# Two-layer hybrid linear-attention model with dense FFN and eight-expert MoE

A Trainium2 kernel in raw Bass, and a series of changes to it. Each change is traced through the code, then its result is given.

The tensor engine runs a fixed list of jobs through four rotating PSUM banks: each job after the first four waits on its bank's `bank_free` count, every job raises `mm_done`, and the scalar or Vector engine that reads the bank releases it. Layer 0 ends in a dense feed-forward block and layer 1 in a router, after which padding brings the job count to `MOE_BASE`, a multiple of four. The sync, tensor, scalar and Vector engines then run `Fori(0, N_EXP)` over eight experts with 44 jobs each: 42 real ones over 14 steps (f, t), and two pads. In a step the scalar engine applies Silu into `fs[t]`, the Vector engine multiplies into `fg[t]`, the tensor engine transposes it, the scalar engine copies it to `fgT[t]`, and mdown accumulates into `facc_ps`. The semaphores esilu_ready, eg_ready, egT_ready and edown_done order these stages, and three of them start with a head start of NT = 2.

## The inputs

The reference program's inputs, by name, type and shape:

~~~text
x: float32 [1, 256, 1024]
c: float32 [1, 1024]
w_ada: float32 [2, 1024, 6144]
b_ada: float32 [2, 6144]
g_mix: float32 [2, 1024]
g_ffn: float32 [2, 1024]
g_final: float32 [1024]
w_in: float32 [2, 1024, 5152]
conv_a: float32 [2, 4, 1536]
a_log: float32 [2, 4]
dt_bias: float32 [2, 4]
norm_a: float32 [2, 128]
conv_b: float32 [2, 4, 512]
b_i: float32 [2, 4]
b_f: float32 [2, 4]
norm_b: float32 [2, 128]
w_gla2: float32 [2, 16, 256]
b_gla: float32 [2, 256]
norm_c: float32 [2, 128]
w_br: float32 [2, 3, 512, 1024]
w_mg: float32 [2, 3, 1024, 1024]
b_mg: float32 [2, 3, 1024]
w_o: float32 [2, 1024, 1024]
w1_d: float32 [1, 1024, 2816]
w3_d: float32 [1, 1024, 2816]
w2_d: float32 [1, 2816, 1024]
w_router: float32 [1, 1024, 8]
b_router: float32 [1, 8]
w1_e: float32 [1, 8, 1024, 3584]
w3_e: float32 [1, 8, 1024, 3584]
w2_e: float32 [1, 8, 3584, 1024]
~~~

## The kernel

This version passes the check below. Parts that the changes do not touch are left out, as marked.

~~~python
from contextlib import ExitStack
import numpy as np
import concourse.bass as bass
from concourse import mybir
F32 = mybir.dt.float32
U32 = mybir.dt.uint32
ACT = mybir.ActivationFunctionType
ALU = mybir.AluOpType
X = mybir.AxisListType.X
P = 128
D = 1024
KD = D // P
SEQ = 256
NT = SEQ // P
L = 64
NCH = SEQ // L
H = 4
DEPTH = 2
W512 = 512
NEG = -1.0e30
EPS = 1e-6
D_FF = 2816
N_EXP = 8
D_FFE = 3584
RING = 7
NBANK = 4
QA, ZA = 0, 1536
AB = 2048
QB, VB, OB = 2056, 2568, 3080
IF = 3592
QC, VC, ZC = 3600, 4112, 4624
GC = 5136
LN_DKA = float(-0.5 * np.log(128.0))
LN_DKB = float(-0.5 * np.log(64.0))
# ... lines 35 to 48 left out
def ffn_widths(dff):
    return [W512] * (dff // W512) + ([dff % W512] if dff % W512 else [])
def job_plan(l):
    j = [("cols", l)]
# ... lines 53 to 61 left out
    for lev in range(1, 6):
        for t in range(NT):
            j += [("X", l, lev, t)]
        for t in range(NT):
            j += ([("Y", l, lev, t)] if lev < 5 else []) + [("YT", l, lev, t)]
    for t in range(NT):
        j += [("U", l, t), ("WT", l, t)]
# ... lines 69 to 87 left out
def ffn_jobs(widths):
    j, last = [], None
    for f in range(len(widths)):
        for t in range(NT):
            j += [("w1", f, t), ("w3", f, t)]
            if last is not None:
                j += [("gT", *last)]
            last = (f, t)
    return j + [("gT", *last)]
def hybrid_kernel(nc, x, c, w_ada, b_ada, g_mix, g_ffn, g_final, w_in, conv_a, a_log, dt_bias, norm_a,
                  conv_b, b_i, b_f, norm_b, w_gla2, b_gla, norm_c, w_br, w_mg, b_mg, w_o,
                  w1_d, w3_d, w2_d, w_router, b_router, w1_e, w3_e, w2_e, out):
    with ExitStack() as ctx:
        sems = {}
        def S(name):
            if name not in sems:
                sems[name] = ctx.enter_context(nc.semaphore(name))
            return sems[name]
        def sb(name, shape, dt=F32):
            return ctx.enter_context(nc.sbuf_tensor(name, shape, dt))
# ... lines 108 to 137 left out
        WORK = 25650
        work = sb("work", [P, WORK])
        used = [0]
        def wk(n, *shape):
            a = used[0]
            used[0] += n
            assert used[0] <= WORK, used
            v = work[:, a:a + n]
            if len(shape) == 2:
                return v.rearrange("p (a b) -> p a b", b=shape[1])
            if len(shape) == 3:
                return v.rearrange("p (a b c) -> p a b c", b=shape[1], c=shape[2])
            return v
# ... lines 151 to 159 left out
        LT = wk(NT * 512, NT, 512)
        AT = wk(NT * 512, NT, 512)
        WB = wk(NT * 512, NT, 512)
        AC = wk(NT * 512, NT, 512)
        Dm = wk(NT * 512, NT, 512)
        DT = wk(NT * 512, NT, 512)
        LB = wk(NT * 512, NT, 512)
        XB = wk(NT * 512, NT, 512)
# ... lines 168 to 170 left out
        UU = wk(NT * 512, NT, 512)
        wT = wk(NT * 512, NT, 512)
        SA = wk(512)
        SB = wk(2 * 129, 2, 129)
        SC = wk(2 * 128, 2, 128)
# ... lines 176 to 197 left out
        RAW, AB_, EX, LG, SP, CUM, TOT = 0, 1, 2, 3, 4, 5, 6
        Z1, Z2, BJ, ZE, AJ = (7, 0), (7, 4), (7, 8), (7, 12), (8, 0)
        def sc(kind, a=0, n=16):
            return scal[:, kind, :, a:a + n]
        def at(where, t=None, n=4):
            k, a = where
            return scal[:, k, :, a:a + n] if t is None else scal[:, k, t, a:a + n]
        CM, MX, MP, MN = (8, 4), (8, 8), (9, 0), (9, 4)
        EZ1, EZ2, EZE, BETA = (10, 0), (10, 4), (10, 8), (9, 8)
        SI, THR, KWS, NZ = (11, 0), (11, 4), (11, 8), (11, 12)
# ... lines 208 to 217 left out
        banks = [ctx.enter_context(nc.psum_tensor(f"bank{i}", [P, 512], F32)) for i in range(8)]
# ... lines 219 to 224 left out
        JOB = {k: i for i, k in enumerate(order)}
        moe_jobs = ffn_jobs(ffn_widths(D_FFE))
        while len(moe_jobs) % NBANK:
            moe_jobs.append(("pad",))
        MJOB = {k: i for i, k in enumerate(moe_jobs)}
        MOE_BASE = len(order)
        while MOE_BASE % NBANK:
            MOE_BASE += 1
        PAD0 = MOE_BASE - len(order)
        def rows(n, o=1):
            return n
        def bc3(ap, n):
            return ap.rearrange("p (a o) -> p a o", o=1).broadcast_to([ap.shape[0], ap.shape[1], n])
        def rep(ap, n):
            return ap.rearrange("p (o w) -> p o w", o=1).broadcast_to([ap.shape[0], n, ap.shape[1]])
        def h4(ap, w=128):
            return ap.rearrange("p (h d) -> p h d", d=w)
# ... lines 242 to 247 left out
            def slab(src, width=W512, kt=4):
                nonlocal n
                if n >= RING:
                    sp.wait_ge(S("slab_used"), n - RING + 1)
                sp.dma_start(ring[:, n % RING, 0:kt, 0:width],
                             src.rearrange("(k p) n -> p k n", p=P)).then_inc(S(f"slab{n % RING}"), 16)
                n += 1
            def rows4(w, k, col, width=W512):
                return w[k * 512:(k + 1) * 512, col:col + width]
# ... lines 257 to 296 left out
            def bcast(dst, src_row):
                return pool.dma_start(dst, src_row)
            pool.dma_start(crow[:], c[0].rearrange("(k p) -> k p", p=P)).then_inc(S("c_landed"), 16)
            k = [0]
            def chain(ins):
                k[0] += 1
                ins.then_inc(S("pool_chain"), 1)
                pool.wait_ge(S("pool_chain"), k[0])
# ... lines 305 to 353 left out
                def small(dst, src):
                    pool.dma_start(dst, src).then_inc(S("small_landed"), 16)
# ... lines 356 to 389 left out
        SMALLS = 21 * 16
        @block.tensor
        def _(pe):
            nj = [0]
            ns = [0]
            lows = [0]
            def begin(key):
                i = nj[0]
                assert order[i] == key, (order[i], key)
                if i >= NBANK:
                    pe.wait_ge(S(f"bank_free{i % NBANK}"), i // NBANK)
                return banks[i % NBANK]
            def end(ins):
                nj[0] += 1
                ins.then_inc(S("mm_done"), 1)
            def slab_at(i):
                pe.wait_ge(S(f"slab{i % RING}"), 16 * (i // RING + 1))
                return ring[:, i % RING]
            def take():
                ns[0] += 1
                return slab_at(ns[0] - 1)
            def mm(o, a, b, start, stop, **kw):
                return pe.matmul(o, a, b, start=start, stop=stop, skip_group_check=True, **kw)
            def T(o, a):
                n = a.shape[0]
                return pe.transpose(o, a, ident[0:n, 0:n])
            def project_cols(key, slabs, fts, release):
                o = begin(key)
                for i, ft in enumerate(fts):
                    for k in range(KD):
                        ins = mm(o[:, i * SEQ:(i + 1) * SEQ], slabs[k // 4][:, k % 4, ft * P:(ft + 1) * P], hT[:, k, :],
                                 k == 0, k == KD - 1)
                end(ins)
            def over_d(o, act_t, slabs, wd=W512):
                for k in range(KD):
                    ins = mm(o[:, 0:wd], act_t[:, k, :], slabs[k // 4][:, k % 4, 0:wd], k == 0, k == KD - 1)
                return ins
            def mods(l, pieces):
                for piece in pieces:
                    for hf in range(2):
                        s = [take(), take()]
                        o = begin(("mod", l, piece, hf))
                        for k in range(KD):
                            ins = mm(o[:], cact[:, k:k + 1].broadcast_to([P, P]), s[k // 4][:, k % 4, :],
                                     k == 0, k == KD - 1)
                        end(ins)
                        release(2)
            pending = []
            def release(n):
                pending.append((nj[0], n))
                if len(pending) > 1:
                    flush()
            def flush():
                upto, n = pending.pop(0)
                pe.wait_ge(S("mm_done"), upto)
                pe.sem_inc(S("slab_used"), n)
            def transposes(key, src_of, n=4):
                o = begin(key)
                for i in range(n):
                    ins = T(o[:, i * P:(i + 1) * P], src_of(i))
                end(ins)
# ... lines 451 to 454 left out
            for l in range(DEPTH):
# ... lines 456 to 461 left out
                def make_hT(which):
                    pe.wait_ge(S("h_ready"), (2 * l + which + 1) * NT)
                    for t in range(NT):
                        for q in range(2):
                            transposes(("hT", l, which, t, q), lambda i: h[:, t, (4 * q + i) * P:(4 * q + i + 1) * P])
                    pe.wait_ge(S("hT_ready"), (2 * l + which + 1) * 4)
# ... lines 468 to 505 left out
                def row_matrix(key, where, mask, t):
                    o = begin(key)
                    if mask is not None:
                        for hh in range(H):
                            mm(o[:, hh * P:(hh + 1) * P], ident[:], mask[:], hh == 0, False)
                    for hh in range(H):
                        ins = mm(o[:, hh * P:(hh + 1) * P],
                                 scal[:, where[0], t, where[1] + hh:where[1] + hh + 1].broadcast_to([P, P]),
                                 ident[:], mask is None and hh == 0, hh == H - 1)
                    end(ins)
                def scores(key, kk, qq):
                    o = begin(key)
                    for hh in range(H):
                        ins = mm(o[:, hh * P:(hh + 1) * P], kk(hh), qq(hh), hh == 0, hh == H - 1)
                    end(ins)
                def by_halves(key, lhs, rhs, rw=slice(0, P)):
                    o = begin(key)
                    for i in range(2):
                        for hh in (i, i + 2):
                            ins = mm(o[rw, hh * P:(hh + 1) * P], lhs(hh), rhs(hh), True, True)
                        if i == 0:
                            ins.then_inc(S("low_half"), 1)
                            lows[0] += 1
                            pe.wait_ge(S("low_half"), lows[0])
                    end(ins)
# ... lines 531 to 654 left out
                if l == 0:
                    widths = ffn_widths(D_FF)
                    last = None
                    def turn(f, t):
                        pe.wait_ge(S("g_ready"), f * NT + t + 1)
                        o = begin(("ffn", l, "gT", f, t))
                        for i in range(widths[f] // P):
                            ins = T(o[:, i * P:(i + 1) * P], fg[t][:, i * P:(i + 1) * P])
                        end(ins)
                    def down(f, t):
                        if t == 0:
                            slabs[f] = [slab_at(slabs[f]), slab_at(slabs[f] + 1)]
                        s = slabs[f]
                        pe.wait_ge(S("gT_ready"), f * NT + t + 1)
                        kt = widths[f] // P
                        for hf in range(2):
                            for k in range(kt):
                                ins = mm(facc_ps[2 * t + hf][:], fgT[t][:, k, :], s[hf][:, k, :], f == 0 and k == 0,
                                         f == len(widths) - 1 and k == kt - 1)
                        ins.then_inc(S("down_done"), 1)
                    slabs = {}
                    steps = [(f, t) for f in range(len(widths)) for t in range(NT)]
                    for i, (f, t) in enumerate(steps):
                        if t == 0:
                            u = [take() for _ in range(4)]
                            slabs[f] = ns[0]
                            ns[0] += 2
                        for j, name in enumerate(("w1", "w3")):
                            o = begin(("ffn", l, name, f, t))
                            end(over_d(o, hT[:, :, t * P:(t + 1) * P], u[2 * j:2 * j + 2], widths[f]))
                        upto = nj[0]
                        if t == 1 and f >= 1:
                            pe.wait_ge(S("down_done"), 2 * f)
                            pe.sem_inc(S("slab_used"), 2)
                        if i > 0:
                            turn(*steps[i - 1])
                            down(*steps[i - 1])
                        if t == 1:
                            pe.wait_ge(S("mm_done"), upto)
                            pe.sem_inc(S("slab_used"), 4)
                    turn(*steps[-1])
                    down(*steps[-1])
                    pe.wait_ge(S("down_done"), 2 * len(widths))
                    pe.sem_inc(S("slab_used"), 2)
                else:
                    o = begin(("router", l))
                    for t in range(NT):
                        for k in range(KD):
                            ins = mm(o[:, 8 * t:8 * t + 8], hT[:, k, t * P:(t + 1) * P], wrt[:, k, :], k == 0, k == KD - 1)
                    end(ins)
            for i in range(PAD0):
                pe.wait_ge(S(f"bank_free{nj[0] % NBANK}"), nj[0] // NBANK)
                pe.wait_ge(S("mm_done"), nj[0])
                pe.sem_inc(S("mm_done"), 1)
                nj[0] += 1
            assert nj[0] == MOE_BASE
            NF = D_FFE // W512
            per, base, jper = 6 * NF, ns[0], len(moe_jobs)
            pe.sem_inc(S("edown_done"), NT)
            with pe.Fori(0, N_EXP) as e:
                cnt = [0]
                def mbegin(key):
                    i = MJOB[key]
                    assert i == cnt[0]
                    pe.wait_ge(S(f"bank_free{i % NBANK}"), e * (jper // NBANK) + (MOE_BASE + i) // NBANK)
                    return banks[i % NBANK]
                def mend(ins):
                    cnt[0] += 1
                    ins.then_inc(S("mm_done"), 1)
                got = [0]
                def mtake():
                    got[0] += 1
                    return mslab(got[0] - 1)
                def mslab(i):
                    i += base
                    pe.wait_ge(S(f"slab{i % RING}"), e * (16 * per // RING) + 16 * (i // RING + 1))
                    return ring[:, i % RING]
                def mturn(f, t):
                    pe.wait_ge(S("eg_ready"), e * (NT * NF) + (NT + f * NT + t + 1))
                    o = mbegin(("gT", f, t))
                    for i in range(4):
                        ins = T(o[:, i * P:(i + 1) * P], fg[t][:, i * P:(i + 1) * P])
                    mend(ins)
                def mdown(f, t):
                    if t == 0:
                        slabs[f] = [mslab(slabs[f]), mslab(slabs[f] + 1)]
                    s = slabs[f]
                    pe.wait_ge(S("egT_ready"), e * (NT * NF) + (NT + f * NT + t + 1))
                    if f == 0:
                        pe.wait_ge(S("facc_free"), e * NT + t + 1)
                    for hf in range(2):
                        for k in range(4):
                            ins = mm(facc_ps[2 * t + hf][:], fgT[t][:, k, :], s[hf][:, k, :], f == 0 and k == 0,
                                     f == NF - 1 and k == 3)
                    ins.then_inc(S("edown_done"), 1)
                steps = [(f, t) for f in range(NF) for t in range(NT)]
                slabs = {}
                for i, (f, t) in enumerate(steps):
                    if t == 0:
                        u = [mtake() for _ in range(4)]
                        slabs[f] = got[0]
                        got[0] += 2
                    for j, name in enumerate(("w1", "w3")):
                        o = mbegin((name, f, t))
                        mend(over_d(o, hT[:, :, t * P:(t + 1) * P], u[2 * j:2 * j + 2]))
                    upto = cnt[0]
                    if t == 1 and f >= 1:
                        pe.wait_ge(S("edown_done"), e * (NT * NF) + (NT + 2 * f))
                        pe.sem_inc(S("slab_used"), 2)
                    if i > 0:
                        pf, pt = steps[i - 1]
                        mturn(pf, pt)
                        mdown(pf, pt)
                    if t == 1:
                        pe.wait_ge(S("mm_done"), e * jper + (MOE_BASE + upto))
                        pe.sem_inc(S("slab_used"), 4)
                pf, pt = steps[-1]
                mturn(pf, pt)
                mdown(pf, pt)
                pe.wait_ge(S("edown_done"), e * (NT * NF) + (NT + 2 * (pf + 1)))
                pe.sem_inc(S("slab_used"), 2)
                while cnt[0] < jper:
                    pe.wait_ge(S(f"bank_free{cnt[0] % NBANK}"), e * (jper // NBANK) + (MOE_BASE + cnt[0]) // NBANK)
                    pe.wait_ge(S("mm_done"), e * jper + (MOE_BASE + cnt[0]))
                    pe.sem_inc(S("mm_done"), 1)
                    cnt[0] += 1
        @block.scalar
        def _(act):
            k = [0]
            def chain(ins):
                k[0] += 1
                ins.then_inc(S("act_chain"), 1)
                act.wait_ge(S("act_chain"), k[0])
            def job(key):
                act.wait_ge(S("mm_done"), JOB[key] + 1)
                return banks[JOB[key] % NBANK]
            def free(key, ins):
                ins.then_inc(S(f"bank_free{JOB[key] % NBANK}"), 1)
            def done(name, ins, n=1):
                ins.then_inc(S(name), n)
            def rstd(dst, src, div):
                chain(act.activation(dst, src, ACT.Ln, bias=cst[:, 0:1], scale=1.0 / div))
                return act.activation(dst, dst, ACT.Exp, scale=-0.5)
            def rms(l, which):
                for t in range(NT):
                    for q in range(2):
                        chain(act.activation(facc_ps[q][:], xs[:, t, q * 512:(q + 1) * 512], ACT.Square,
                                             accum_out=st[:, 4 * t + q:4 * t + q + 1]))
                    chain(act.activation(st[:, 4 * t + 2:4 * t + 3], st[:, 4 * t:4 * t + 1], ACT.Identity,
                                         bias=st[:, 4 * t + 1:4 * t + 2]))
                    done("rstd_ready", rstd(st[:, 4 * t + 3:4 * t + 4], st[:, 4 * t + 2:4 * t + 3], D))
            act.wait_ge(S("consts_ready"), 1)
            act.wait_ge(S("c_turned"), 1)
            done("cact_ready", act.activation(cact[:], banks[7][:, 0:8], ACT.Silu))
            for l in range(DEPTH):
                if l == 0:
                    act.wait_ge(S("x_landed"), 16)
                    act.wait_ge(S("cact_ready"), 1)
                else:
                    act.wait_ge(S("x_ready"), 2 * NT * l)
                rms(l, 0)
# ... lines 816 to 818 left out
                def copy_hT(which):
                    for t in range(NT):
                        for q in range(2):
                            b = job(("hT", l, which, t, q))
                            chain(act.activation(hT[:, 4 * q:4 * q + 4, t * P:(t + 1) * P], h4(b[:]), ACT.Copy))
                            act.sem_inc(S(f"bank_free{JOB[('hT', l, which, t, q)] % NBANK}"), 1)
                            act.sem_inc(S("hT_ready"), 1)
                copy_hT(0)
                b = job(("gT", l))
                chain(act.activation(gTs[0:16, :], b[0:16, 0:SEQ], ACT.Copy))
                act.sem_inc(S(f"bank_free{JOB[('gT', l)] % NBANK}"), 1)
                act.sem_inc(S("gTs_ready"), 1)
                act.wait_ge(S("abs_ready"), 2 * l + 1)
# ... lines 832 to 844 left out
                for i in range(2):
                    b = job(("qkC", l, i))
                    chain(act.activation(fC[:, 2 * i:2 * i + 2, :].rearrange("p a b -> p (a b)"), b[:], ACT.Copy,
                                         scale=0.125 if i == 0 else 1.0))
                    act.sem_inc(S(f"bank_free{JOB[('qkC', l, i)] % NBANK}"), 1)
                act.sem_inc(S("fC_ready"), 1)
                act.wait_ge(S("glaexp_in"), l + 1)
# ... lines 852 to 856 left out
                for name, dst, fn in (("zA", zA, ACT.Silu), ("vB", None, ACT.Copy), ("oB", oBg, ACT.Sigmoid),
                                      ("vC", vC, ACT.Copy), ("zC", zC, ACT.Silu)):
                    for t in range(NT):
                        b = job((name, l, t))
                        d = dst[:, t, :] if dst is not None else vB[:, t, :, 0:128]
                        chain(act.activation(d, b[:] if dst is not None else h4(b[:]), fn))
                        act.sem_inc(S(f"bank_free{JOB[(name, l, t)] % NBANK}"), 1)
                        act.sem_inc(S("tok_ready"), 1)
                for t in range(NT):
# ... lines 866 to 868 left out
                    chain(act.activation(sq[0], b[:], ACT.Square))
                    act.sem_inc(S(f"bank_free{JOB[('TQ', l, t)] % NBANK}"), 1)
                    act.sem_inc(S("sq_ready"), 1)
                    b = job(("TK", l, t))
# ... lines 873 to 875 left out
                    chain(act.activation(sq[1], b[:], ACT.Square))
                    act.sem_inc(S(f"bank_free{JOB[('TK', l, t)] % NBANK}"), 1)
                    act.sem_inc(S("sq_ready"), 1)
                act.wait_ge(S("ss_ready"), l + 1)
# ... lines 880 to 885 left out
                for t in range(NT):
                    for name, dst in (("R1", LT), ("R2", AT)):
                        b = job((name, l, t))
                        for hh in range(H):
                            ins = act.activation(dst[:, t, hh * P:(hh + 1) * P], b[:, hh * P:(hh + 1) * P], ACT.Exp,
                                                 bias=scal[:, BJ[0], t, BJ[1] + hh:BJ[1] + hh + 1])
                            if hh < H - 1:
                                ins.then_inc(S("act_chain"), 1)
                                k[0] += 1
                            else:
                                chain(ins)
                        act.sem_inc(S(f"bank_free{JOB[(name, l, t)] % NBANK}"), 1)
                        act.sem_inc(S("decayA_ready"), 1)
                for t in range(NT):
                    b = job(("WT", l, t))
                    chain(act.activation(wT[:, t, :], b[:], ACT.Copy))
                    act.sem_inc(S(f"bank_free{JOB[('WT', l, t)] % NBANK}"), 1)
                    act.sem_inc(S("wT_ready"), 1)
                act.wait_ge(S("stabB_ready"), l + 1)
# ... lines 905 to 909 left out
                for t in range(NT):
                    b = job(("RB", l, t))
                    for hh in range(H):
                        chain(act.activation(WB[:, t, hh * P:(hh + 1) * P], b[:, hh * P:(hh + 1) * P], ACT.Exp,
                                             bias=scal[:, BJB[0], t, BJB[1] + hh:BJB[1] + hh + 1]))
                    act.sem_inc(S(f"bank_free{JOB[('RB', l, t)] % NBANK}"), 1)
                    act.sem_inc(S("decayB_ready"), 1)
                for g in range(3):
# ... lines 918 to 925 left out
                for g in range(3):
                    for t in range(NT):
                        key = ("yT", l, g, t)
                        b = job(key)
                        chain(act.activation(yTv[g][:, :, t * P:(t + 1) * P], h4(b[:]), ACT.Copy))
                        act.sem_inc(S(f"bank_free{JOB[key] % NBANK}"), 1)
                        act.sem_inc(S("yT_ready"), 1)
                m = 0
                for g in range(3):
                    for hf in range(2):
                        for t in range(NT):
# ... lines 937 to 940 left out
                            chain(act.activation(mg_s[m % 2], b[:], ACT.Sigmoid))
                            act.sem_inc(S(f"bank_free{JOB[key] % NBANK}"), 1)
                            act.sem_inc(S("mgate_ready"), 1)
                            m += 1
                for t in range(NT):
                    for q in range(2):
                        key = ("mT", l, t, q)
                        b = job(key)
                        chain(act.activation(mT[:, 4 * q:4 * q + 4, t * P:(t + 1) * P], h4(b[:]), ACT.Copy))
                        act.sem_inc(S(f"bank_free{JOB[key] % NBANK}"), 1)
                        act.sem_inc(S("mT_ready"), 1)
                act.wait_ge(S("x_ready"), (2 * l + 1) * NT)
                rms(l, 1)
                copy_hT(1)
                if l == 0:
                    widths = ffn_widths(D_FF)
                    steps = [(f, t) for f in range(len(widths)) for t in range(NT)]
                    def gT_copy(f, t):
                        key = ("ffn", l, "gT", f, t)
                        b = job(key)
                        if f > 0:
                            act.wait_ge(S("down_done"), f * NT + t - 1)
                        kt = widths[f] // P
                        chain(act.activation(fgT[t][:, 0:kt, :], b[:, 0:widths[f]].rearrange("p (a b) -> p a b", b=P),
                                             ACT.Copy))
                        act.sem_inc(S(f"bank_free{JOB[key] % NBANK}"), 1)
                        act.sem_inc(S("gT_ready"), 1)
                    for i, (f, t) in enumerate(steps):
                        b = job(("ffn", l, "w1", f, t))
                        if f > 0:
                            act.wait_ge(S("g_ready"), (f - 1) * NT + t + 1)
                        done("silu_ready", act.activation(fs[t][:, 0:widths[f]], b[:, 0:widths[f]], ACT.Silu))
                        act.wait_ge(S("silu_ready"), f * NT + t + 1)
                        act.sem_inc(S(f"bank_free{JOB[('ffn', l, 'w1', f, t)] % NBANK}"), 1)
                        if i > 0:
                            gT_copy(*steps[i - 1])
                    gT_copy(*steps[-1])
            act.wait_ge(S("route_in"), 1)
            done("route_exp", act.activation(comb[:], comb[:], ACT.Exp))
            NF = D_FFE // W512
            jper = len(moe_jobs)
            act.sem_inc(S("egT_ready"), NT)
            with act.Fori(0, N_EXP) as e:
                def mjob(key):
                    act.wait_ge(S("mm_done"), e * jper + (MOE_BASE + MJOB[key] + 1))
                    return banks[MJOB[key] % NBANK]
                def mcopy(f, t):
                    b = mjob(("gT", f, t))
                    act.wait_ge(S("edown_done"), e * (NT * NF) + (f * NT + t + 1))
                    act.activation(fgT[t], h4(b[:]), ACT.Copy).then_inc(S("egT_ready"), 1)
                    act.wait_ge(S("egT_ready"), e * (NT * NF) + (NT + f * NT + t + 1))
                    act.sem_inc(S(f"bank_free{MJOB[('gT', f, t)] % NBANK}"), 1)
                steps = [(f, t) for f in range(NF) for t in range(NT)]
                for i, (f, t) in enumerate(steps):
                    b = mjob(("w1", f, t))
                    act.wait_ge(S("eg_ready"), e * (NT * NF) + (f * NT + t + 1))
                    act.activation(fs[t], b[:], ACT.Silu).then_inc(S("esilu_ready"), 1)
                    act.wait_ge(S("esilu_ready"), e * (NT * NF) + (f * NT + t + 1))
                    act.sem_inc(S(f"bank_free{MJOB[('w1', f, t)] % NBANK}"), 1)
                    if i > 0:
                        mcopy(*steps[i - 1])
                mcopy(*steps[-1])
            act.wait_ge(S("x_ready"), 2 * NT * DEPTH)
            rms(DEPTH, 0)
        @block.vector
        def _(v):
            k = [0]
            def chain(ins):
                k[0] += 1
                ins.then_inc(S("dve_chain"), 1)
                v.wait_ge(S("dve_chain"), k[0])
            def job(key):
                v.wait_ge(S("mm_done"), JOB[key] + 1)
                return banks[JOB[key] % NBANK]
            def fr(key):
                v.sem_inc(S(f"bank_free{JOB[key] % NBANK}"), 1)
            def tt(o, a, b, op=ALU.mult):
                return v.tensor_tensor(o, a, b, op)
            def normalise(l, which):
                chain(v.scalar_tensor_tensor(mod[:, 1, :], mod[:, 1, :], 1.0, grow, ALU.add, ALU.mult))
                for t in range(NT):
                    v.wait_ge(S("rstd_ready"), (2 * l + which) * NT + t + 1)
                    chain(v.scalar_tensor_tensor(h[:, t, :], xs[:, t, :], st[:, 4 * t + 3:4 * t + 4], mod[:, 1, :],
                                                 ALU.mult, ALU.mult))
                    chain(tt(h[:, t, :], h[:, t, :], mod[:, 0, :], ALU.add))
                    v.sem_inc(S("h_ready"), 1)
            def add_mod(l, piece, slot):
                for hf in range(2):
                    b = job(("mod", l, piece, hf))
                    s = mod[:, slot, hf * 512:(hf + 1) * 512]
                    chain(tt(s, b[:], s, ALU.add))
                    fr(("mod", l, piece, hf))
            v.wait_ge(S("consts_ready"), 1)
            v.wait_ge(S("x_landed"), 16)
            for l in range(DEPTH):
                v.wait_ge(S("small_landed"), SMALLS * (l + 1))
                b = job(("cols", l))
                chain(v.tensor_copy(cols[:], b[:, 0:66]))
                fr(("cols", l))
                add_mod(l, 0, 0)
                add_mod(l, 1, 1)
                normalise(l, 0)
                b = job(("small", l))
                pv = b[:, 0:32].rearrange("p (t n) -> p t n", n=16)
# ... lines 1045 to 1072 left out
                for i in range(8):
                    key = ("qkvA", l, i) if i < 6 else ("qkB", l, i - 6)
                    b = job(key)
                    for j in range(2):
                        f = 2 * i + j
                        dst = fA[:, f, :] if i < 6 else fB[:, f - 12, :]
                        src = b[:, j * SEQ:(j + 1) * SEQ]
                        tap = lambda q: cols[:, 4 * f + q:4 * f + q + 1]
# ... lines 1081 to 1303 left out
                for g in range(3):
                    for hf in range(2):
                        for t in range(NT):
# ... lines 1307 to 1309 left out
                            if g == 0:
                                chain(tt(dst, b[:], mg_s[m % 2]))
                            else:
                                chain(tt(mg_s[m % 2], b[:], mg_s[m % 2]))
                                chain(tt(dst, dst, mg_s[m % 2], ALU.add))
# ... lines 1315 to 1317 left out
                def residual(bank_ap, gate, t, hf, tmp):
                    cs = slice(hf * 512, (hf + 1) * 512)
                    chain(tt(tmp, bank_ap, mod[:, gate, cs]))
                    chain(tt(xs[:, t, cs], xs[:, t, cs], tmp, ALU.add))
# ... lines 1322 to 1330 left out
                if l == 0:
# ... lines 1332 to 1343 left out
                    for t in range(NT):
                        for hf in range(2):
                            residual(facc_ps[2 * t + hf][:], 3, t, hf, Dm[:, 0, :])
                        v.sem_inc(S("x_ready"), 1)
                else:
                    b = job(("router", l))
                    lg = LT[:, 0, 0:16].rearrange("p (t n) -> p t n", n=8)
                    chain(tt(lg, b[:, 0:16].rearrange("p (t n) -> p t n", n=8), rep(brt[:], NT), ALU.add))
                    fr(("router", l))
                    cmp = LT[:, 0, 64:128].rearrange("p (a b) -> p a b", b=8)
                    eq = LT[:, 0, 128:192].rearrange("p (a b) -> p a b", b=8)
                    lower = LT[:, 0, 192:256].rearrange("p (a b) -> p a b", b=8)
                    chain(v.memset(lower, 0.0))
                    for i in range(1, 8):
                        chain(v.memset(lower[:, i, 0:i], 1.0))
                    sel = LT[:, 0, 256:272].rearrange("p (t n) -> p t n", n=8)
                    top = st[:, 32:34]
                    for t in range(NT):
                        mine = bc3(lg[:, t, :], 8)
                        other = rep(lg[:, t, :], 8)
                        chain(tt(cmp, other, mine, ALU.is_gt))
                        chain(tt(eq, other, mine, ALU.is_equal))
                        chain(tt(eq, eq, lower))
                        chain(tt(cmp, cmp, eq, ALU.add))
                        chain(v.tensor_reduce(sel[:, t, :], cmp, X, ALU.add))
                        chain(v.tensor_scalar(sel[:, t, :], sel[:, t, :], 2.0, None, ALU.is_lt))
                        chain(v.tensor_reduce(top[:, t:t + 1], lg[:, t, :], X, ALU.max))
                        chain(v.tensor_scalar(comb[:, t, :], lg[:, t, :], top[:, t:t + 1], None, ALU.subtract))
                    v.sem_inc(S("route_in"), 1)
                    v.wait_ge(S("route_exp"), 1)
                    for t in range(NT):
                        chain(tt(comb[:, t, :], comb[:, t, :], sel[:, t, :]))
                        chain(v.tensor_reduce(top[:, t:t + 1], comb[:, t, :], X, ALU.add))
                        chain(v.reciprocal(top[:, t:t + 1], top[:, t:t + 1]))
                        chain(v.tensor_scalar(comb[:, t, :], comb[:, t, :], top[:, t:t + 1], None, ALU.mult))
                    chain(v.memset(facc, 0.0))
            NF = D_FFE // W512
            jper = len(moe_jobs)
            v.sem_inc(S("facc_free"), NT)
            for i in range(len(order), MOE_BASE):
                v.wait_ge(S("mm_done"), i + 1)
                v.sem_inc(S(f"bank_free{i % NBANK}"), 1)
            v.sem_inc(S("eg_ready"), NT)
            with v.Fori(0, N_EXP) as e:
                for f in range(NF):
                    for t in range(NT):
                        i = MJOB[("w3", f, t)]
                        v.wait_ge(S("mm_done"), e * jper + (MOE_BASE + i + 1))
                        v.wait_ge(S("esilu_ready"), e * (NT * NF) + (f * NT + t + 1))
                        v.wait_ge(S("egT_ready"), e * (NT * NF) + (f * NT + t + 1))
                        v.tensor_tensor(fg[t], fs[t], banks[i % NBANK][:], ALU.mult).then_inc(S("eg_ready"), 1)
                        v.wait_ge(S("eg_ready"), e * (NT * NF) + (NT + f * NT + t + 1))
                        v.sem_inc(S(f"bank_free{i % NBANK}"), 1)
                for i, key in enumerate(moe_jobs):
                    if key == ("pad",):
                        v.wait_ge(S("mm_done"), e * jper + (MOE_BASE + i + 1))
                        v.sem_inc(S(f"bank_free{i % NBANK}"), 1)
                v.wait_ge(S("edown_done"), e * (NT * NF) + (NT + NT * NF))
                for t in range(NT):
                    for hf in range(2):
                        dst = facc[:, t, hf * 512:(hf + 1) * 512]
                        v.scalar_tensor_tensor(dst, facc_ps[2 * t + hf][:], comb[:, t, bass.ds(e, 1)], dst,
                                               ALU.mult, ALU.add).then_inc(S("facc_done"), 1)
                    v.wait_ge(S("facc_done"), e * (2 * NT) + (2 * t + 2))
                    v.sem_inc(S("facc_free"), 1)
            for t in range(NT):
                chain(tt(facc[:, t, :], facc[:, t, :], mod[:, 3, :]))
                chain(tt(xs[:, t, :], xs[:, t, :], facc[:, t, :], ALU.add))
                v.sem_inc(S("x_ready"), 1)
            v.wait_ge(S("gfinal_landed"), 16)
            for t in range(NT):
                v.wait_ge(S("rstd_ready"), 2 * DEPTH * NT + t + 1)
                chain(stt(xs[:, t, :], xs[:, t, :], st[:, 4 * t + 3:4 * t + 4], grow, ALU.mult, ALU.mult))
                v.sem_inc(S("y_ready"), 1)
_INS = ["x", "c", "w_ada", "b_ada", "g_mix", "g_ffn", "g_final", "w_in", "conv_a", "a_log", "dt_bias", "norm_a",
        "conv_b", "b_i", "b_f", "norm_b", "w_gla2", "b_gla", "norm_c", "w_br", "w_mg", "b_mg", "w_o",
        "w1_d", "w3_d", "w2_d", "w_router", "b_router", "w1_e", "w3_e", "w2_e"]
def kernel(**inputs):
    import numpy as _np
    import concourse.bacc as _bacc
    from concourse import mybir as _mybir
    from concourse.bass_utils import run_bass_kernel_spmd as _run
    nc = _bacc.Bacc("TRN2", target_bir_lowering=False, num_devices=1)
    arrays, args = {}, []
    for name in _INS:
        a = _np.ascontiguousarray(inputs[name])
        arrays[f"in_{name}_dram"] = a
        args.append(nc.dram_tensor(f"in_{name}_dram", a.shape, _mybir.dt.from_np(a.dtype), kind="ExternalInput").ap())
    args.append(nc.dram_tensor("out_0_dram", (1, SEQ, D), F32, kind="ExternalOutput").ap())
    hybrid_kernel(nc, *args)
    r = _run(nc, [arrays], core_ids=[0])
    return r.results[0]["out_0_dram"]
~~~

## The check

Each version is built for the chip and then run in the instruction-level simulator with its race detector on. The run must end, and the outputs must be finite and agree with the reference within bounds. A version can fail by a data race (a PSUM bank conflict among them), a semaphore race, a deadlock, NaN or inf, wrong values, a read of memory that it has not written, or a refusal by the build. The simulator fills memory that was never written with NaN and refuses most reads of bytes that still belong to an earlier tile.

## Change 1, to the kernel above

~~~diff
--- before.py
+++ after.py
@@ -1390,15 +1390,15 @@
                         i = MJOB[("w3", f, t)]
                         v.wait_ge(S("mm_done"), e * jper + (MOE_BASE + i + 1))
                         v.wait_ge(S("esilu_ready"), e * (NT * NF) + (f * NT + t + 1))
-                        v.wait_ge(S("egT_ready"), e * (NT * NF) + (f * NT + t + 1))
+                        v.wait_ge(S("egT_ready"), e * (NT * NF) + ((f - 1) * NT + t + 1 if f else 0))
                         v.tensor_tensor(fg[t], fs[t], banks[i % NBANK][:], ALU.mult).then_inc(S("eg_ready"), 1)
-                        v.wait_ge(S("eg_ready"), e * (NT * NF) + (NT + f * NT + t + 1))
+                        v.wait_ge(S("eg_ready"), e * (NT * NF) + (f * NT + t + 1))
                         v.sem_inc(S(f"bank_free{i % NBANK}"), 1)
                 for i, key in enumerate(moe_jobs):
                     if key == ("pad",):
                         v.wait_ge(S("mm_done"), e * jper + (MOE_BASE + i + 1))
                         v.sem_inc(S(f"bank_free{i % NBANK}"), 1)
-                v.wait_ge(S("edown_done"), e * (NT * NF) + (NT + NT * NF))
+                v.wait_ge(S("edown_done"), e * (NT * NF) + NT * NF)
                 for t in range(NT):
                     for hf in range(2):
                         dst = facc[:, t, hf * 512:(hf + 1) * 512]
~~~

In the expert loop, the change lowers the counts that the Vector engine awaits on egT_ready, eg_ready and edown_done, and leaves every increment as it was. Two things are to be checked: whether the eg_ready wait ahead of the bank_free increment still implies that the multiply has finished reading its bank, and whether the edown_done wait still implies that every mdown of the expert has finished writing facc_ps.

`v.sem_inc(S("eg_ready"), NT)` still runs before the loop, so with NF = 7 the multiply of step s = f * NT + t raises eg_ready to 14e + s + 3. The wait asks 14e + s + 1, which the head start or an earlier multiply supplies, so `bank_free` can rise while the multiply still reads. The bank's next user is job i + 4. For steps 1 to 12 that is gT of the same step (3s + 4 against 3s). For step 0 it is job 5, behind gT(0, 0), and for step 13 a pad, behind gT(6, 1). Each gT first passes mturn's unchanged wait on 14e + s + 3, so no write meets the read.

edown_done also starts at 2, so 14e + 14 leaves two mdowns uncovered. Ahead of that wait, the Vector engine awaits mm_done for pads 42 and 43, which the tensor engine adds only after its own wait on 14e + 16. All 14 mdowns are complete.

The lowered egT_ready wait leaves `fg[t]` safe: mm_done for w3 already counts the earlier gT that read it.

Verdict: it passes the check.

Result: the version passed the check.

## Change 2, on top of change 1

~~~diff
--- before.py
+++ after.py
@@ -710,7 +710,6 @@
             assert nj[0] == MOE_BASE
             NF = D_FFE // W512
             per, base, jper = 6 * NF, ns[0], len(moe_jobs)
-            pe.sem_inc(S("edown_done"), NT)
             with pe.Fori(0, N_EXP) as e:
                 cnt = [0]
                 def mbegin(key):
@@ -730,7 +729,7 @@
                     pe.wait_ge(S(f"slab{i % RING}"), e * (16 * per // RING) + 16 * (i // RING + 1))
                     return ring[:, i % RING]
                 def mturn(f, t):
-                    pe.wait_ge(S("eg_ready"), e * (NT * NF) + (NT + f * NT + t + 1))
+                    pe.wait_ge(S("eg_ready"), e * (NT * NF) + (f * NT + t + 1))
                     o = mbegin(("gT", f, t))
                     for i in range(4):
                         ins = T(o[:, i * P:(i + 1) * P], fg[t][:, i * P:(i + 1) * P])
@@ -739,7 +738,7 @@
                     if t == 0:
                         slabs[f] = [mslab(slabs[f]), mslab(slabs[f] + 1)]
                     s = slabs[f]
-                    pe.wait_ge(S("egT_ready"), e * (NT * NF) + (NT + f * NT + t + 1))
+                    pe.wait_ge(S("egT_ready"), e * (NT * NF) + (f * NT + t + 1))
                     if f == 0:
                         pe.wait_ge(S("facc_free"), e * NT + t + 1)
                     for hf in range(2):
@@ -759,7 +758,7 @@
                         mend(over_d(o, hT[:, :, t * P:(t + 1) * P], u[2 * j:2 * j + 2]))
                     upto = cnt[0]
                     if t == 1 and f >= 1:
-                        pe.wait_ge(S("edown_done"), e * (NT * NF) + (NT + 2 * f))
+                        pe.wait_ge(S("edown_done"), e * (NT * NF) + 2 * f)
                         pe.sem_inc(S("slab_used"), 2)
                     if i > 0:
                         pf, pt = steps[i - 1]
@@ -771,7 +770,7 @@
                 pf, pt = steps[-1]
                 mturn(pf, pt)
                 mdown(pf, pt)
-                pe.wait_ge(S("edown_done"), e * (NT * NF) + (NT + 2 * (pf + 1)))
+                pe.wait_ge(S("edown_done"), e * (NT * NF) + 2 * (pf + 1))
                 pe.sem_inc(S("slab_used"), 2)
                 while cnt[0] < jper:
                     pe.wait_ge(S(f"bank_free{cnt[0] % NBANK}"), e * (jper // NBANK) + (MOE_BASE + cnt[0]) // NBANK)
@@ -979,7 +978,8 @@
             done("route_exp", act.activation(comb[:], comb[:], ACT.Exp))
             NF = D_FFE // W512
             jper = len(moe_jobs)
-            act.sem_inc(S("egT_ready"), NT)
+            for b in range(NBANK):
+                pass
             with act.Fori(0, N_EXP) as e:
                 def mjob(key):
                     act.wait_ge(S("mm_done"), e * jper + (MOE_BASE + MJOB[key] + 1))
@@ -1000,6 +1000,9 @@
                     if i > 0:
                         mcopy(*steps[i - 1])
                 mcopy(*steps[-1])
+                for key in moe_jobs:
+                    if key == ("pad",):
+                        pass
             act.wait_ge(S("x_ready"), 2 * NT * DEPTH)
             rms(DEPTH, 0)
         @block.vector
~~~

The change removes the increments of edown_done and egT_ready by NT before the expert loop, lowers the tensor engine's waits by NT, and adds two empty loops to the scalar block. Two things are to be checked: whether the edown_done and egT_ready counts awaited in mcopy can be reached without work that needs that copy, and whether mturn's eg_ready wait implies that fg[t] is written.

With the head starts gone, only mdown raises edown_done and only mcopy's activation raises egT_ready. At e = 0, mcopy(0, 0) waits for edown_done >= 1 before its activation, and mdown(0, 0) waits for egT_ready >= 1, which that activation would give. Neither count can be reached without the other. The scalar engine comes to this circle only after mjob has seen gT(0, 0) complete, so the second place is met first.

There mturn(0, 0) waits for eg_ready >= 1. `v.sem_inc(S("eg_ready"), NT)` still stands ahead of the Vector loop and raises the count to 2 before any multiply. Silu(0, 0) passes its wait on the same 2, then raises esilu_ready and `bank_free0`.

The first lets the multiply write `fg[0]`. The second lets mbegin start gT(0, 0), job 4 in bank 0, whose transposes read `fg[0]`. No wait places that read after that write, so the two engines race on `fg[0]`, and on a chip the transposes can take stale data.

Verdict: it fails with a data race.

Result: the version failed with a data race.

~~~text
RaceCondition: Single-core race (core 0)
READ(work) without proper synchronization with prior op WRITE(work) which is DVE instruction #749, but this READ is only synchronized with DVE instructions through #748.
Prior Instruction I-8567 : DVE TensorTensor wait:S[egT_ready]>=R[DVE_tmp_8561] out=[dt.float32@work_set+19464:[[25650, 128], [1, 512]]] in=[dt.float32@work_set+18440:[[25650, 128], [1, 512]], dt.float32@bank1_set:[[512, 128], [1, 512]]] op=AluOpType.mult  update:S[eg_ready]++1
Current Instruction I-4240 :  PE Matmult wait:S[bank_free0]>=R[PE_tmp_4237] out=[dt.float32@bank0_set:[[512, 128], [1, 128]]] in=[dt.float32@ident_set:[[128, 128], [1, 128]], dt.float32@work_set+19464:[[25650, 128], [1, 128]]] start_tensor_calc=True stop_tensor_calc=True is_transpose=True tile_size=(128, 128) tile_position=(0, 0) 
~~~

## Change 3, on top of change 1

~~~diff
--- before.py
+++ after.py
@@ -710,7 +710,6 @@
             assert nj[0] == MOE_BASE
             NF = D_FFE // W512
             per, base, jper = 6 * NF, ns[0], len(moe_jobs)
-            pe.sem_inc(S("edown_done"), NT)
             with pe.Fori(0, N_EXP) as e:
                 cnt = [0]
                 def mbegin(key):
@@ -730,7 +729,7 @@
                     pe.wait_ge(S(f"slab{i % RING}"), e * (16 * per // RING) + 16 * (i // RING + 1))
                     return ring[:, i % RING]
                 def mturn(f, t):
-                    pe.wait_ge(S("eg_ready"), e * (NT * NF) + (NT + f * NT + t + 1))
+                    pe.wait_ge(S("eg_ready"), e * (NT * NF) + (f * NT + t + 1))
                     o = mbegin(("gT", f, t))
                     for i in range(4):
                         ins = T(o[:, i * P:(i + 1) * P], fg[t][:, i * P:(i + 1) * P])
@@ -739,7 +738,7 @@
                     if t == 0:
                         slabs[f] = [mslab(slabs[f]), mslab(slabs[f] + 1)]
                     s = slabs[f]
-                    pe.wait_ge(S("egT_ready"), e * (NT * NF) + (NT + f * NT + t + 1))
+                    pe.wait_ge(S("egT_ready"), e * (NT * NF) + (f * NT + t + 1))
                     if f == 0:
                         pe.wait_ge(S("facc_free"), e * NT + t + 1)
                     for hf in range(2):
@@ -759,7 +758,7 @@
                         mend(over_d(o, hT[:, :, t * P:(t + 1) * P], u[2 * j:2 * j + 2]))
                     upto = cnt[0]
                     if t == 1 and f >= 1:
-                        pe.wait_ge(S("edown_done"), e * (NT * NF) + (NT + 2 * f))
+                        pe.wait_ge(S("edown_done"), e * (NT * NF) + 2 * f)
                         pe.sem_inc(S("slab_used"), 2)
                     if i > 0:
                         pf, pt = steps[i - 1]
@@ -771,7 +770,7 @@
                 pf, pt = steps[-1]
                 mturn(pf, pt)
                 mdown(pf, pt)
-                pe.wait_ge(S("edown_done"), e * (NT * NF) + (NT + 2 * (pf + 1)))
+                pe.wait_ge(S("edown_done"), e * (NT * NF) + 2 * (pf + 1))
                 pe.sem_inc(S("slab_used"), 2)
                 while cnt[0] < jper:
                     pe.wait_ge(S(f"bank_free{cnt[0] % NBANK}"), e * (jper // NBANK) + (MOE_BASE + cnt[0]) // NBANK)
@@ -979,21 +978,22 @@
             done("route_exp", act.activation(comb[:], comb[:], ACT.Exp))
             NF = D_FFE // W512
             jper = len(moe_jobs)
-            act.sem_inc(S("egT_ready"), NT)
+            for b in range(NBANK):
+                pass
             with act.Fori(0, N_EXP) as e:
                 def mjob(key):
                     act.wait_ge(S("mm_done"), e * jper + (MOE_BASE + MJOB[key] + 1))
                     return banks[MJOB[key] % NBANK]
                 def mcopy(f, t):
                     b = mjob(("gT", f, t))
-                    act.wait_ge(S("edown_done"), e * (NT * NF) + (f * NT + t + 1))
+                    act.wait_ge(S("edown_done"), e * (NT * NF) + (f * NT + t - 1 if f else 0))
                     act.activation(fgT[t], h4(b[:]), ACT.Copy).then_inc(S("egT_ready"), 1)
-                    act.wait_ge(S("egT_ready"), e * (NT * NF) + (NT + f * NT + t + 1))
+                    act.wait_ge(S("egT_ready"), e * (NT * NF) + (f * NT + t + 1))
                     act.sem_inc(S(f"bank_free{MJOB[('gT', f, t)] % NBANK}"), 1)
                 steps = [(f, t) for f in range(NF) for t in range(NT)]
                 for i, (f, t) in enumerate(steps):
                     b = mjob(("w1", f, t))
-                    act.wait_ge(S("eg_ready"), e * (NT * NF) + (f * NT + t + 1))
+                    act.wait_ge(S("eg_ready"), e * (NT * NF) + ((f - 1) * NT + t + 1 if f else 0))
                     act.activation(fs[t], b[:], ACT.Silu).then_inc(S("esilu_ready"), 1)
                     act.wait_ge(S("esilu_ready"), e * (NT * NF) + (f * NT + t + 1))
                     act.sem_inc(S(f"bank_free{MJOB[('w1', f, t)] % NBANK}"), 1)
@@ -1383,7 +1383,6 @@
             for i in range(len(order), MOE_BASE):
                 v.wait_ge(S("mm_done"), i + 1)
                 v.sem_inc(S(f"bank_free{i % NBANK}"), 1)
-            v.sem_inc(S("eg_ready"), NT)
             with v.Fori(0, N_EXP) as e:
                 for f in range(NF):
                     for t in range(NT):
~~~

The change removes the increments of edown_done, egT_ready and eg_ready by NT before the expert loop and lowers the tensor and scalar engines' waits on them. Two things are to be checked: whether mcopy's edown_done wait implies that the previous mdown reading fgT[t] has finished, across experts too, and whether the eg_ready wait before Silu is reachable and implies that the multiply reading fs[t] has finished.

With no head start, mdown of step s = f * NT + t raises edown_done to 14e + s + 1 (NT = 2, NF = 7). For f >= 1, mcopy(f, t) waits for 14e + s - 1, the value set by mdown(f - 1, t), the previous reader of `fgT[t]`. For f = 0 it waits for 14e, which takes in both f = 6 mdowns of the expert before. Those mdowns stand ahead of gT(f, t) in the tensor program and use copies already made, so the count is reached and covers the read.

The multiply of step s raises eg_ready to 14e + s + 1. For f >= 1, Silu waits for 14e + s - 1, set by multiply (f - 1, t), the previous reader of `fs[t]`; for f = 0 it waits for 14e. The scalar engine has by then finished the mcopy of that multiply's step or a later one, whose gT needed the same multiply, so the wait is reachable.

mturn's and mdown's 14e + s + 1 and the Vector engine's 14e + s + 1 and 14e + 14 now match their producers exactly.

Verdict: it passes the check.

Result: the version passed the check.
